# A change to a kernel

A Trainium2 kernel in raw Bass. Each change is traced through the code before it is run; then its result is given, and at the end why.

## The inputs

From the reference program:

~~~python
D_MODEL = 1024
BATCH = 1
SEQ = 256
DEPTH = 2
DEC_BATCH = 8
DEC_SEQ = 1
PAST_LEN = 2048
PAGE_SIZE = 128
POOL_WIDTH = D_MODEL // 2
LRU_WIDTH = D_MODEL - POOL_WIDTH
MIX_WIDTH = POOL_WIDTH + LRU_WIDTH
IN_WIDTH = POOL_WIDTH + 2 * LRU_WIDTH
POOL_WINDOWS = (2, 4, 8, 16)
N_POOL_GROUPS = len(POOL_WINDOWS)
POOL_GROUP_DIM = POOL_WIDTH // N_POOL_GROUPS
POOL_BUF = max(POOL_WINDOWS) - 1
N_LRU_HEADS = 8
LRU_HEAD_DIM = LRU_WIDTH // N_LRU_HEADS
CONV_WIDTH = 4
LRU_C = 8.0
D_FF = 128 * int(round(8 * D_MODEL / 3 / 128))
N_MOD = 9
ALPHA = (2 * DEPTH) ** 0.25
BETA = (8 * DEPTH) ** -0.25
LN_EPS = 1e-5
kernel_name = "hybrid_pool_rglru_macaron_deepnorm_step"
_drawn_inputs = setup_inputs
def setup_inputs(seed: int = 0) -> dict:
    key = jax.random.key(seed)
    ks = jax.random.split(key, 32)
    f32 = jnp.float32
    n = lambda k, s, sc: jax.random.normal(k, s, f32) * sc
    u = jax.random.uniform(ks[20], (DEPTH, LRU_WIDTH), f32, 0.9, 0.999)
    s = u ** (1.0 / LRU_C)
    lam = jnp.log(s) - jnp.log1p(-s)
    return {
        "x_prompt": n(ks[0], (BATCH, SEQ, D_MODEL), 1.0),
        "x_sample": n(ks[1], (DEC_BATCH, DEC_SEQ, D_MODEL), 1.0),
        "state_pool": n(ks[2], (DEPTH, DEC_BATCH, POOL_BUF, POOL_WIDTH), 1.0),
        "state_conv": n(ks[3], (DEPTH, DEC_BATCH, CONV_WIDTH - 1, LRU_WIDTH), 1.0),
        "state_rglru": n(ks[4], (DEPTH, DEC_BATCH, LRU_WIDTH), 0.5),
        "c_prompt": n(ks[5], (BATCH, D_MODEL), 1.0),
        "c_sample": n(ks[6], (DEC_BATCH, D_MODEL), 1.0),
        "w_ada": n(ks[7], (DEPTH, D_MODEL, N_MOD * D_MODEL), 0.1 * D_MODEL ** -0.5),
        "b_ada": n(ks[8], (DEPTH, N_MOD * D_MODEL), 0.01),
        "ffn1_wgu": n(ks[9], (DEPTH, D_MODEL, 2 * D_FF), D_MODEL ** -0.5),
        "ffn1_wdown": n(ks[10], (DEPTH, D_FF, D_MODEL), BETA * D_FF ** -0.5),
        "w_in": n(ks[11], (DEPTH, D_MODEL, IN_WIDTH), D_MODEL ** -0.5),
        "w_out": n(ks[12], (DEPTH, MIX_WIDTH, D_MODEL), BETA * MIX_WIDTH ** -0.5),
        "w_pool": n(ks[13], (DEPTH, N_POOL_GROUPS, POOL_GROUP_DIM, POOL_GROUP_DIM), POOL_GROUP_DIM ** -0.5),
        "pool_scale": 1.0 + n(ks[14], (DEPTH, POOL_WIDTH), 0.1),
        "conv_w": n(ks[15], (DEPTH, CONV_WIDTH, LRU_WIDTH), CONV_WIDTH ** -0.5),
        "conv_b": n(ks[16], (DEPTH, LRU_WIDTH), 0.01),
        "w_rg_a": n(ks[17], (DEPTH, N_LRU_HEADS, LRU_HEAD_DIM, LRU_HEAD_DIM), LRU_HEAD_DIM ** -0.5),
        "b_rg_a": n(ks[18], (DEPTH, LRU_WIDTH), 0.01),
        "w_rg_x": n(ks[19], (DEPTH, N_LRU_HEADS, LRU_HEAD_DIM, LRU_HEAD_DIM), LRU_HEAD_DIM ** -0.5),
        "b_rg_x": n(ks[21], (DEPTH, LRU_WIDTH), 0.01),
        "lru_lambda": lam,
        "ffn2_wgu": n(ks[22], (DEPTH, D_MODEL, 2 * D_FF), D_MODEL ** -0.5),
        "ffn2_wdown": n(ks[23], (DEPTH, D_FF, D_MODEL), BETA * D_FF ** -0.5),
        "ln_g": 1.0 + n(ks[24], (DEPTH, 3, D_MODEL), 0.02),
        "ln_b": n(ks[25], (DEPTH, 3, D_MODEL), 0.02),
    }
def setup_inputs(seed=0):
    import zlib
    import numpy as np
    out = dict(_drawn_inputs(seed))
    spreads = {}
    factors = {'b_rg_a': 26.194, 'b_rg_x': 8.0}
    for name, (base, spread) in spreads.items():
        noise = np.random.default_rng([zlib.crc32(name.encode()), seed]).standard_normal(out[name].shape)
        drawn = base * np.exp(spread * noise) if base else spread * noise
        out[name] = __import__('jax').numpy.asarray(drawn.astype(out[name].dtype))
    for name, factor in factors.items():
        out[name] = (out[name] * factor).astype(out[name].dtype)
    return out
~~~

## The kernel

This version passes the check below. Parts that the changes do not touch are left out, as marked.

~~~python
from contextlib import ExitStack
import concourse.bass as bass
from concourse import mybir
from concourse.alu_op_type import AluOpType as ALU
ACT = mybir.ActivationFunctionType
F32 = mybir.dt.float32
F32R = mybir.dt.float32r
AX_X = mybir.AxisListType.X
P = 128
SLOTS = 3
ADA_SLOTS = 4
WINDOWS = (2, 4, 8, 16)
VECTOR_STEPS = 174
class Own:
    def __init__(self, eng, sem):
        self.eng, self.sem, self.base, self.n = eng, sem, 0, 0
    def did(self, ins):
        ins.then_inc(self.sem, 1)
        self.n += 1
    def wait(self):
        self.eng.wait_ge(self.sem, self.base + self.n)
    def then(self, ins):
        self.did(ins)
        self.wait()
def trunk(nc: bass.Bass, x_prompt, x_sample, state_pool, state_conv, state_rglru, c_prompt, c_sample,
# ... lines 26 to 29 left out
    TP = x_prompt.shape[1]
    B = x_sample.shape[0]
    T = TP + B
    DT = D // P
    FT = ffn1_wdown.shape[1] // P
    WT = pool_scale.shape[1] // P
    BUF = state_pool.shape[2]
    CW = conv_w.shape[1]
# ... lines 38 to 43 left out
    assert (TP, DT, FT, WT, CW, HD, BUF) == (256, 8, 21, 4, 4, 64, 15)
    UP_UNITS, DOWN_UNITS, IN_UNITS, OUT_UNITS = FT, 12, 6, 6
    UNITS = 2 * (UP_UNITS + DOWN_UNITS) + IN_UNITS + OUT_UNITS
    UP = (0, UP_UNITS + DOWN_UNITS + IN_UNITS + OUT_UNITS)
    DOWN = (UP[0] + UP_UNITS, UP[1] + UP_UNITS)
    IN = DOWN[0] + DOWN_UNITS
# ... lines 50 to 56 stand in the diff
    N_PARAM = 17
    with ExitStack() as ctx:
        def sb(name, shape, dt=F32, c=ctx):
            return c.enter_context(nc.sbuf_tensor(name, shape, dt))
# ... lines 61 to 68 left out
        m_hi = sb("m_hi", [P, DT, T], F32R)
        m_lo = sb("m_lo", [P, DT, T], F32R)
# ... lines 71 to 73 left out
        with ExitStack() as c2:
            win_a = sb("win_a", [P, WT, BUF + T], c=c2)
            win_b = sb("win_b", [P, WT, BUF + T], c=c2)
            up = sb("up", [P, WT, BUF + T], c=c2)
            ul = sb("ul", [P, WT, CW - 1 + T], c=c2)
            xc = sb("xc", [P, WT, T], c=c2)
            rg = sb("rg", [P, WT, T], c=c2)
            ig = sb("ig", [P, WT, T], c=c2)
            av = sb("av", [P, WT, T], c=c2)
            tt = sb("tt", [P, WT, T], c=c2)
# ... lines 84 to 94 left out
        zsum = sb("zsum", [P, T])
# ... lines 96 to 106 left out
        inv_head = sb("inv_head", [P, WT, 16])
# ... lines 108 to 114 left out
        us = sb("us", [P, WT, B, BUF + 1])
        uls = sb("uls", [P, WT, B, CW])
        prod = sb("prod", [P, WT, B, CW])
        small = sb("small", [P, WT, B])
        h0 = sb("h0", [P, WT, B])
        wp = sb("wp", [P, WT, P])
        wg = sb("wg", [P, 2, WT, P])
# ... lines 122 to 127 stand in the diff
        pscT, cbT, baT, bxT, lamT = (qT[:, WT * i:WT * (i + 1)] for i in (0, 5, 6, 7, 8))
        cwT = qT[:, WT:5 * WT].rearrange("p (k m) -> p k m", k=CW)
        c8, nc8 = sp[:, 0], sp[:, 1]
# ... lines 131 to 139 left out
        units_done = sem("units_done")
        gate_read = sem("gate_read")
        up_read = sem("up_read")
        pair_read = sem("pair_read")
# ... lines 144 to 149 left out
        m_hi_done = sem("m_hi_done")
        m_ready = sem("m_ready")
# ... lines 152 to 163 left out
        x_ready = sem("x_ready")
        coef_ready = sem("coef_ready")
        sample_full = sem("sample_full")
        in_read = sem("in_read")
        gates_read = sem("gates_read")
        gelu_done = sem("gelu_done")
        xc_ready = sem("xc_ready")
        gate_mm = sem("gate_mm")
        sig_done = sem("sig_done")
        pooled_ready = sem("pooled_ready")
        pool_mm = sem("pool_mm")
        ypool_done = sem("ypool_done")
        decay_done = sem("decay_done")
        ratio_ready = sem("ratio_ready")
        root_done = sem("root_done")
        ylru_done = sem("ylru_done")
        scan_done = sem("scan_done")
        out_read = sem("out_read")
# ... lines 182 to 192 left out
        vector_steps = sem("vector_steps")
# ... lines 194 to 201 left out
        def _(sync):
            with sync.Fori(0, DEPTH) as l:
                def slot_free(unit):
                    sync.wait_ge(lo_split, l * UNITS + unit + 1)
                def load_unit(unit, slot, halves):
                    slot_free(unit)
                    for dst, src in halves:
                        sync.dma_start(dst, src).then_inc(w_landed[slot], 16)
                def tiles(slot, c):
# ... lines 211 to 214 left out
                def load_down(f, pair, third, unit):
                    dst, src = tiles(third, 2 * P), down_view[f][l, third, pair]
                    load_unit(unit, third, [(dst[:, 0:4], src[:, 0:4]), (dst[:, 4:7], src[:, 4:7])])
                def load_ada(v):
                    for c in range(CHUNKS):
                        sync.wait_ge(ada_used, l * (NMOD * CHUNKS) + (v * CHUNKS + c + 1))
                        sync.dma_start(ada_raw[:, c], ada_view[l, v, c]).then_inc(ada_landed[c], 16)
# ... lines 222 to 235 left out
                load_ada(G1)
                load_downs(0, 0, 2)
                load_ada(S2)
# ... lines 239 to 262 stand in the diff
            sync.dma_start(y_prompt.rearrange("o (a p) d -> p (o a) d", p=P), y_rows).then_inc(y_stored, 16)
            sync.dma_start(y_sample.rearrange("b o d -> (b o) d"), ys_rows[:]).then_inc(y_stored, 16)
            sync.wait_ge(y_stored, 32)
        @block.gpsimd
        def _(pool):
# ... lines 268 to 271 left out
            pool.memset(wg[:], 0.0).then_inc(consts, 1)
            for g, w in enumerate(WINDOWS):
                pool.memset(inv_head[:, g, w - 1:16], 1.0 / w).then_inc(consts, 1)
                for t in range(w - 1):
                    pool.memset(inv_head[:, g, t:t + 1], 1.0 / (t + 1)).then_inc(consts, 1)
# ... lines 277 to 284 left out
            with pool.Fori(0, DEPTH) as l:
                def load(dst, src):
                    pool.dma_start(dst, src).then_inc(param_landed, 16)
# ... lines 288 to 304 left out
                pool.dma_start(pool_sample[l, :, 0:BUF - 1], state_pool[l, :, 1:BUF]).then_inc(stored, 16)
                pool.dma_start(conv_sample[l, :, 0:CW - 2], state_conv[l, :, 1:CW - 1]).then_inc(stored, 16)
                for i, (g, b) in enumerate(((last_ln[:, 0], last_ln[:, 1]), (ln_gT[:, 0], ln_bT[:, 0]),
# ... lines 308 to 311 left out
                    for m in range(DT):
                        pool.wait_ge(normed, l * (3 * DT) + (i * DT + m + 1))
                        pool.tensor_tensor(x[:, m], z[:, m], wide(g), ALU.mult).then_inc(x_scaled, 1)
                    for m in range(DT):
                        pool.wait_ge(x_scaled, l * (3 * DT) + (i * DT + m + 1))
                        pool.tensor_tensor(x[:, m], x[:, m], wide(b), ALU.add).then_inc(x_ready, 1)
                pool.wait_ge(rows_ready, (l + 1) * 3)
                for dst, a, b in ((pool_prompt[l, 0], 0, BUF), (pool_sample[l, :, BUF - 1], BUF, BUF + B),
# ... lines 320 to 322 left out
                    pool.dma_start(dst, s_rows[a:b, :]).then_inc(stored, 16)
                pool.wait_ge(stored, (l + 1) * (8 * 16))
        @block.tensor
        def _(pe):
            def transpose_rows(out, rows):
                return pe.transpose(out, rows, ident[0:rows.shape[0], 0:rows.shape[0]])
            pe.wait_ge(consts, 6 + WT + sum(w - 1 for w in WINDOWS))
# ... lines 330 to 334 left out
            for m in range(DT):
# ... lines 336 to 340 left out
                transpose_rows(b[:, TP:T], xs_rows[:, m * P:(m + 1) * P]).then_inc(init_out, 1)
            pe.wait_ge(init_read, 1)
            pe.wait_ge(normed, DT)
            def layer(l):
                def unit_ready(unit):
                    pe.wait_ge(lo_split, l * UNITS + unit + (1 + SLOTS))
# ... lines 347 to 352 left out
                def ada_part(v, h):
                    if h == 0:
                        pe.wait_ge(mod_read, l * NMOD + (v + 1))
                    for c in (2 * h, 2 * h + 1):
                        pe.wait_ge(ada_landed[c], (l * NMOD + (v + 1)) * 16)
                    pe.wait_ge(part_ready, l * (NMOD * HALVES) + (v * HALVES + h + 1))
                    for k in range(DT):
                        for g in range(4):
                            c, a = 2 * h + g // 2, P * (g % 2)
                            mm = pe.matmul(bank[ADA_PART[h]][32 * g:32 * g + 32, 0:P], cT[:, k, :],
                                           ada_raw[:, c, k, a:a + P], start=k == 0, stop=k == DT - 1,
                                           tile_position=(0, 32 * g))
                            if k == DT - 1 and g % 2:
                                mm.then_inc(ada_used, 1)
                def ada_turn(v, h):
                    pe.wait_ge(part_ready, l * (NMOD * HALVES) + (v * HALVES + h + 3))
# ... lines 369 to 379 stand in the diff
                def variance(i):
                    for m in range(DT):
                        if m % 2 == 0:
# ... lines 383 to 395 stand in the diff
                    for third in range(3):
                        unit_ready(half * 6 + (DOWN[f] + 3 * pair + third))
                        pe.wait_ge(h_ready, l * (2 * FT) + (f * FT + 7 * (third + 1) + 1))
                        if third == 0:
                            pe.wait_ge(up_read, l * (2 * FT) + (f * FT + FT - 2 + pair + 3))
                            pe.wait_ge(pair_read, l * 8 + half * 2 + (f * 4 + pair + 1))
# ... lines 402 to 406 left out
                        mm.then_inc(units_done, 1)
                def feed_forward(f, vectors):
                    with pe.Fori(0, UP_UNITS // SLOTS) as r:
                        for j in range(SLOTS):
# ... lines 411 to 417 left out
                            for k in range(DT):
                                if j == 0:
                                    inputs_ready(f * (2 * DT + 2), k)
                                mm = product(bank[2 * j][:, 0:T], *weight(j, k), m_hi[:, k], m_lo[:, k],
                                             k == 0, k == DT - 1)
                            mm.then_inc(gate_done, 1)
                            pe.wait_ge(up_read, turn)
                            for k in range(DT):
# ... lines 426 to 432 stand in the diff
                            if pair == 1:
                                ada(vectors[1])
                    else:
                        with pe.Fori(0, 2) as half:
                            for pair in range(2):
# ... lines 438 to 440 left out
                for m in range(WT):
                    transpose_rows(bank[0][:, m * 120:(m + 1) * 120], s_rows[0:B * BUF, m * P:(m + 1) * P])
                for m in range(WT):
                    transpose_rows(bank[1][:, m * 32:(m + 1) * 32], r_rows[:, m * P:(m + 1) * P])
                transpose_rows(bank[1][:, 128:248], p_rows[0:120, :])
# ... lines 446 to 456 stand in the diff
                                inputs_ready(DT, k)
# ... lines 458 to 480 stand in the diff
                    if i % 3 == 0:
                        inputs_ready(2 * DT, kh)
                    for m in range(n):
                        for k in range(4):
                            mm = product(bank[m0 + m][:, 0:T], *weight(i % SLOTS, k * n + m),
                                         m_hi[:, 4 * kh + k], m_lo[:, 4 * kh + k],
                                         kh == 0 and k == 0, kh == 1 and k == 3)
                    mm.then_inc(units_done, 1)
                def turn_rows():
                    for b, src, a, n in ((2, up, TP, BUF + B), (3, ul, TP, CW - 1 + B), (4, hs, TP - 1, 1 + B)):
# ... lines 491 to 498 stand in the diff
                variance(2)
            with pe.Fori(0, DEPTH) as l:
                layer(l)
            for m in range(DT):
# ... lines 503 to 508 left out
                pe.transpose(b[0:B, TP:TP + P], x[:, m, TP:T], ident[:]).then_inc(fin_out, 1)
        @block.scalar
        def _(act):
# ... lines 512 to 517 left out
            def layer(l):
                def split(unit, rounds, slot):
                    act.wait_ge(w_landed[slot], (l * ROUNDS + rounds + 1) * 32)
                    act.wait_ge(units_done, l * UNITS + unit + 1)
                    act.activation(w_hi[:, slot], raw[:, slot], ACT.Copy).then_inc(hi_split, 1)
                def split_at(unit):
                    split(unit, unit // SLOTS, unit % SLOTS)
                def ada_copy(v, halves=(0, 1)):
                    for h in halves:
                        act.wait_ge(ada_used, l * (NMOD * CHUNKS) + (v * CHUNKS + 2 * h + 2 + ADA_SLOTS))
                        act.activation(part[:, h], bank[ADA_PART[h]][:, 0:P], ACT.Copy).then_inc(part_ready, 1)
                def norm(i, v):
                    act.activation(spare[:], eps[:], ACT.Sqrt)
                    if v is not None:
                        ada_copy(v, (0,))
                    for g in range(DT // 2):
                        act.wait_ge(centred, l * (3 * DT // 2) + (i * DT // 2 + g + 1))
                        act.activation(sq[:, 2 * g:2 * g + 2], z[:, 2 * g:2 * g + 2], ACT.Square).then_inc(squared, 1)
                    if v is not None:
                        ada_copy(v, (1,))
                    act.wait_ge(stat_out, l * 6 + (2 * i + 2))
                    act.activation(rstd[:], bank[VAR][:, 0:T], ACT.Sqrt, bias=eps[:]).then_inc(std_ready, 1)
                def modulate(i):
                    first = (0, DT, 2 * DT + 2)[i]
                    act.wait_ge(coef_ready, l * 3 + (i + 1))
                    for m in range(DT + 1):
                        if m < DT:
                            act.wait_ge(normed, l * (3 * DT) + (i * DT + m + 1))
                            act.activation(sq[:, m, 0:TP], z[:, m, 0:TP], ACT.Identity, scale=coef[:, 0, m, 0:1],
                                           bias=coef[:, 1, m, 0:1]).then_inc(m_full, 1)
                        if m == 0:
                            act.wait_ge(sample_full, l * 3 + (i + 1))
                        else:
                            act.wait_ge(m_full, l * (3 * DT) + (i * DT + m))
                            act.activation(m_hi[:, m - 1], sq[:, m - 1], ACT.Copy).then_inc(m_hi_done, 1)
                def feed_forward(f, vectors):
                    with act.Fori(0, UP_UNITS // SLOTS) as r:
                        for j in range(SLOTS):
# ... lines 556 to 561 left out
                            act.activation(h_hi[:, r * SLOTS + j], h_full[:], ACT.Copy).then_inc(h_hi_done, 1)
                    ada_copy(vectors[0])
                    for i in range(DOWN_UNITS - (2 if f else 0)):
                        split_at(DOWN[f] + i + 2)
                        if i == 1 and f == 0:
                            act.wait_ge(lam_ready, l + 1)
                            act.activation(sp[:, 4], sp[:, 3], ACT.Exp).then_inc(lam_exp, 1)
# ... lines 569 to 571 left out
                ada_copy(S1)
                ada_copy(SC1)
                modulate(0)
                split_at(1)
                feed_forward(0, [G1, S2])
# ... lines 577 to 583 stand in the diff
                        for j in range(2):
# ... lines 585 to 615 stand in the diff
                modulate(2)
                feed_forward(1, [G3])
                norm(2, None)
# ... lines 619 to 621 left out
        def _(dve):
# ... lines 623 to 634 left out
            def layer(l):
                own.base, own.n = l * VECTOR_STEPS + prologue, 0
                def split(unit, slot):
                    dve.wait_ge(hi_split, l * UNITS + unit + 1)
                    dve.tensor_tensor(w_lo[:, slot], raw[:, slot], w_hi[:, slot].bitcast(F32), ALU.subtract)\
                       .then_inc(lo_split, 1)
                def finish_vector(v):
                    dve.wait_ge(mod_out, l * NMOD + (v + 1))
                    turned = bank[ADA_OUT][:, P:3 * P].rearrange("p (m c) -> p m c", c=32)[:, :, 0:C]
                    dve.tensor_tensor(mod[:, v], turned, bias_mod[:, v].unsqueeze(2).broadcast_to([P, DT, C]), ALU.add)\
                       .then_inc(mod_read, 1)
                    if v in (SC1, SC2, SC3):
                        dve.wait_ge(mod_read, l * NMOD + (v + 2))
                        own.did(dve.tensor_scalar(mod[:, v], mod[:, v], 1.0, None, ALU.add))
                    if v in (G1, G2, G3):
                        factor = (1.0 if v == G2 else 0.5) / ALPHA
                        dve.wait_ge(mod_read, l * NMOD + (v + 2))
                        own.did(dve.tensor_scalar(mod[:, v], mod[:, v], factor, factor, ALU.mult, ALU.add))
                def coefficients(shift, scale, g, b):
                    own.wait()
                    g, b = (a.unsqueeze(2).broadcast_to([P, DT, C]) for a in (g, b))
                    own.then(dve.tensor_tensor(coef[:, 1], mod[:, scale], b, ALU.mult))
                    own.did(dve.tensor_tensor(coef[:, 1], coef[:, 1], mod[:, shift], ALU.add))
                    dve.tensor_tensor(coef[:, 0], mod[:, scale], g, ALU.mult).then_inc(coef_ready, 1)
                def modulate_samples(i):
                    dve.wait_ge(coef_ready, l * 3 + (i + 1))
                    own.then(dve.tensor_tensor(sq[:, :, TP:T], z[:, :, TP:T], coef[:, 0, :, 1:C], ALU.mult))
                    dve.tensor_tensor(sq[:, :, TP:T], sq[:, :, TP:T], coef[:, 1, :, 1:C], ALU.add)\
                       .then_inc(sample_full, 1)
                def split_input(i):
                    for m in range(DT):
# ... lines 666 to 672 stand in the diff
                        own.did(dve.scalar_tensor_tensor(z[:, m, 0:TP], bank[b][:, 0:TP], mod[:, gate, m, 0:1],
                                                         x[:, m, 0:TP], ALU.mult, ALU.add))
                        o = dve.tensor_tensor(z[:, m, TP:T], bank[b][:, TP:T], mod[:, gate, m, 1:C], ALU.mult)
                        if (m, b) != tiles[-1]:
                            own.did(o)
                    o.then_inc(read[0], 1)
                    dve.wait_ge(*read)
                    m0, n = tiles[0][0], len(tiles)
# ... lines 681 to 705 stand in the diff
                    for m in range(DT):
                        dve.tensor_tensor(z[:, m, 0:TP], z[:, m, 0:TP], rstd[:, 0:TP], ALU.mult).then_inc(normed, 1)
                        if m == 1 and scale is not None:
                            modulate_samples(i + 1)
                def negative_lambda():
                    own.did(dve.tensor_scalar(sp[:, 2], lamT, -1.0, None, ALU.mult))
                    own.wait()
# ... lines 713 to 729 left out
                def feed_forward(f, gate, between):
                    with dve.Fori(0, UP_UNITS // SLOTS) as r:
                        for j in range(SLOTS):
# ... lines 733 to 735 left out
                            dve.wait_ge(units_done, l * UNITS + r * SLOTS + (UP[f] + j + 1 + SLOTS))
# ... lines 737 to 741 left out
                            dve.tensor_tensor(h_lo[:, r * SLOTS + j], h_full[:],
                                              h_hi[:, r * SLOTS + j].bitcast(F32), ALU.subtract)\
                               .then_inc(h_ready, 1)
# ... lines 745 to 751 stand in the diff
                        if i == 3 and f == 0:
                            softplus()
                        if i == 5 and len(between) > 1:
                            finish_vector(between[1])
                        if i % 3 == 2:
# ... lines 757 to 763 stand in the diff
                own.did(dve.tensor_copy(qT[:], bank[1][:, 248:284]))
                turned = bank[1][:, 0:WT * 32].rearrange("p (m r) -> p m r", r=32)
                for m in range(WT):
                    own.did(dve.tensor_copy(uls[:, m, :, 0:CW - 1],
                                            turned[:, m, 0:B * (CW - 1)].rearrange("p (b t) -> p b t", b=B)))
                dve.tensor_copy(h0[:], turned[:, :, 24:24 + B]).then_inc(prep_read, 1)
# ... lines 770 to 779 left out
                coefficients(S1, SC1, last_ln[:, 0], last_ln[:, 1])
                modulate_samples(0)
                split_input(0)
                dve.wait_ge(x_ready, l * (3 * DT) + DT)
                own.did(dve.tensor_copy(last_ln[:, 0], ln_gT[:, 2]))
# ... lines 785 to 876 stand in the diff
                norm(2)
                assert own.n == VECTOR_STEPS, own.n
            with dve.Fori(0, DEPTH) as l:
# ... lines 880 to 886 left out
            for m in range(DT):
                dve.wait_ge(fin_out, m + 1)
                dve.tensor_copy(y_rows[:, :, m * P:(m + 1) * P], bank[m % 2][:, 0:TP].rearrange("p (a d) -> p a d", a=2))
                dve.tensor_copy(ys_rows[:, m * P:(m + 1) * P], bank[m % 2][0:B, TP:TP + P]).then_inc(fin_read, 1)
# ... lines 891 to 914 left out
~~~

## The check

Each version is built for the chip and then run in the instruction-level simulator with its race detector on. The run must end, and the outputs must be finite and agree with the reference within bounds. A version can fail by a data race, a semaphore race, a deadlock, NaN or inf, wrong values, a read of memory that it has not written, or a refusal by the build. The simulator fills memory that was never written with NaN and refuses most reads of bytes that still belong to an earlier tile. The race detector takes semaphore waits and drains, with what follows from them, as order. Queue order serves between TensorE's matmuls and transposes, except in the row-tile case below; on another engine it does not order a compute instruction's write after an earlier compute instruction's read, whatever the distance. It also counts as data races, when nothing orders them, two engines on one PSUM bank and 32-partition quadrant, reads included; two matmuls from different row tiles of one tiling mode into one bank and quadrant; and two Pool instructions in which different Q7 cores both read or both write the same 16 partitions, the cores being counted from each operand's start partition. A wait on an engine's compute instruction covers its earlier compute instructions. Most reads of SBUF or PSUM bytes last written under another tensor's name are refused, padding included.

## Change 1, to the kernel above

~~~diff
--- before.py
+++ after.py
@@ -50,7 +50,7 @@
     OUT = IN + IN_UNITS
     ROUNDS = UNITS // SLOTS
     assert UNITS % SLOTS == 0
-    OUT_PLAN = [(m, n, kh) for kh in range(2) for m, n in ((0, 3), (3, 3), (6, 2))]
+    OUT_PLAN = [(0, 2, 0), (2, 3, 0), (5, 3, 0), (5, 3, 1), (2, 3, 1), (0, 2, 1)]
     S1, SC1, G1, S2, SC2, G2, S3, SC3, G3 = range(NMOD)
     CHUNKS = 4
     HALVES = 2
@@ -122,6 +122,7 @@
         bank = [ctx.enter_context(nc.psum_tensor(f"bank{i}", [P, 512], F32)) for i in range(8)]
         ADA_PART, ADA_OUT = (6, 7), 6
         MEAN, VAR = 4, 5
+        GATE_BANKS = (2, 3, 4, 5, 0, 1, 2, 3)
         bias_mod = pT[:, 0:NMOD * DT].rearrange("p (v m) -> p v m", v=NMOD)
         ln_gT = pT[:, NMOD * DT:NMOD * DT + 3 * DT].rearrange("p (v m) -> p v m", v=3)
         ln_bT = pT[:, NMOD * DT + 3 * DT:NMOD * DT + 6 * DT].rearrange("p (v m) -> p v m", v=3)
@@ -239,24 +240,24 @@
                 load_downs(0, 2)
                 load_ada(SC2)
                 for i in range(IN_UNITS):
+                    if i == 3:
+                        load_ada(G2)
                     dst = tiles(i % SLOTS, 2 * P)
                     load_unit(IN + i, i % SLOTS, [(dst[:, 4 * k:4 * k + 4], in_view[l, i, :, 4 * k:4 * k + 4])
                                                   for k in range(2)])
-                    if i == 2:
-                        load_ada(G2)
                 for i, (m, n, kh) in enumerate(OUT_PLAN):
+                    if i == 3:
+                        load_ada(S3)
                     dst = raw[:, i % SLOTS, 0:4 * n * P].rearrange("p (k c) -> p k c", c=n * P)
                     load_unit(OUT + i, i % SLOTS,
                               [(dst[:, 2 * k:2 * k + 2],
                                 out_view[l, :, 4 * kh + 2 * k:4 * kh + 2 * k + 2, m * P:(m + n) * P])
                                for k in range(2)])
-                    if i == 0:
-                        load_ada(S3)
                 for j in range(SLOTS):
                     load_gate_up(1, j, UP[1] + j, j)
                 load_ada(SC3)
+                load_ada(G3)
                 load_gate_up_rest(1)
-                load_ada(G3)
                 load_downs(1)
             sync.wait_ge(fin_read, DT)
             y_rows = z[:].rearrange("p m t -> p (m t)")[:, 0:2 * D].rearrange("p (a d) -> p a d", a=2)
@@ -369,11 +370,13 @@
                     mm = pe.transpose(bank[ADA_OUT][:, (h + 1) * P:(h + 2) * P], part[:, h], ident[:])
                     if h:
                         mm.then_inc(mod_out, 1)
-                def ada(v):
-                    ada_part(v, 0)
+                def ada_rest(v):
                     ada_part(v, 1)
                     ada_turn(v, 0)
                     ada_turn(v, 1)
+                def ada(v):
+                    ada_part(v, 0)
+                    ada_rest(v)
                 def mean(i):
                     pe.wait_ge(sums_ready, l * 3 + (i + 1))
                     pe.matmul(bank[MEAN][:, 0:T], mean_w[:], zsum[:], start=True, stop=True).then_inc(stat_out, 1)
@@ -383,13 +386,12 @@
                             pe.wait_ge(squared, l * (3 * DT // 2) + (i * DT // 2 + m // 2 + 1))
                         mm = pe.matmul(bank[VAR][:, 0:T], mean_w[:], sq[:, m], start=m == 0, stop=m == DT - 1)
                     mm.then_inc(stat_out, 1)
-                def norm_beside(i, v):
+                def norm_beside(i, v, after):
                     ada_part(v, 0)
                     mean(i)
-                    ada_part(v, 1)
+                    ada_rest(v)
                     variance(i)
-                    ada_turn(v, 0)
-                    ada_turn(v, 1)
+                    ada_part(after, 0)
                 def inputs_ready(first, k):
                     pe.wait_ge(m_ready, l * (3 * DT + 2) + (first + k + 1))
                 def down_pair(f, half, pair):
@@ -426,7 +428,10 @@
                                 mm = product(bank[2 * j + 1][:, 0:T], *weight(j, DT + k), m_hi[:, k], m_lo[:, k],
                                              k == 0, k == DT - 1)
                             mm.then_inc(units_done, 1)
-                    ada(vectors[0])
+                    if f:
+                        ada_rest(vectors[0])
+                    else:
+                        ada(vectors[0])
                     if len(vectors) > 1:
                         for pair in range(4):
                             down_pair(f, pair // 2, pair % 2)
@@ -446,11 +451,23 @@
                 transpose_rows(bank[1][:, 248:284], q_rows[0:36, :]).then_inc(prep_out, 1)
                 ada(SC1)
                 feed_forward(0, [G1, S2])
-                norm_beside(0, SC2)
+                norm_beside(0, SC2, G2)
+                def recurrence_gates():
+                    pe.wait_ge(xc_ready, l + 1)
+                    pe.wait_ge(in_read, l * 4 + 4)
+                    for i, b in enumerate(GATE_BANKS):
+                        if i >= 6:
+                            pe.wait_ge(sig_done, l * (2 * WT) + i - 5)
+                        pe.matmul(bank[b][:, 0:T], wg[:, i // WT, i % WT, :], xc[:, i % WT, :],
+                                  start=True, stop=True).then_inc(gate_mm, 1)
                 for u in range(IN_UNITS):
+                    if u == 4:
+                        ada_rest(G2)
+                        recurrence_gates()
+                        pe.wait_ge(sig_done, (l + 1) * (2 * WT))
                     unit_ready(IN + u)
-                    if u >= 3:
-                        pe.wait_ge(in_read, l * 4 + (u - 2))
+                    if u == 3:
+                        pe.wait_ge(in_read, l * 4 + 1)
                     for i in range(2):
                         for k in range(DT):
                             if u == 0 and i == 0:
@@ -458,23 +475,15 @@
                             mm = product(bank[2 * (u % 3) + i][:, 0:T], *weight(u % SLOTS, 2 * k + i),
                                          m_hi[:, k], m_lo[:, k], k == 0, k == DT - 1)
                     mm.then_inc(units_done, 1)
-                ada(G2)
-                pe.wait_ge(xc_ready, l + 1)
-                pe.wait_ge(in_read, l * 4 + 4)
-                pe.wait_ge(gates_read, l * 2 + 2)
-                gate_bank = (0, 1, 2, 3, 4, 5, 0, 1)
-                for i in range(2 * WT):
-                    if i >= 6:
-                        pe.wait_ge(sig_done, l * (2 * WT) + i - 5)
-                    pe.matmul(bank[gate_bank[i]][:, 0:T], wg[:, i // WT, i % WT, :], xc[:, i % WT, :],
-                              start=True, stop=True).then_inc(gate_mm, 1)
                 pe.wait_ge(pooled_ready, l + 1)
                 for g in range(WT):
-                    pe.wait_ge(sig_done, l * (2 * WT) + 3 + g)
-                    pe.matmul(bank[2 + g][:, 0:T], wp[:, g, :], z[:, g, :], start=True, stop=True)\
+                    if g == 2:
+                        pe.wait_ge(gates_read, l * 2 + 1)
+                    pe.matmul(bank[g][:, 0:T], wp[:, g, :], z[:, g, :], start=True, stop=True)\
                       .then_inc(pool_mm, 1)
                 ada(S3)
                 pe.wait_ge(ypool_done, l * WT + WT)
+                pe.wait_ge(gates_read, l * 2 + 2)
                 pe.wait_ge(mod_read, l * NMOD + (S3 + 2))
                 for i, (m0, n, kh) in enumerate(OUT_PLAN):
                     unit_ready(OUT + i)
@@ -491,8 +500,8 @@
                         for m in range(WT):
                             t = pe.transpose(bank[b][0:n, m * P:(m + 1) * P], src[:, m, a:a + n], ident[:])
                         t.then_inc(rows_out, 1)
-                pe.wait_ge(out_read, l * 3 + 3)
-                norm_beside(1, SC3)
+                pe.wait_ge(out_read, l * 3 + 1)
+                norm_beside(1, SC3, G3)
                 turn_rows()
                 feed_forward(1, [G3])
                 mean(2)
@@ -577,7 +586,26 @@
                 norm(0, SC2)
                 modulate(1)
                 for i in range(IN_UNITS):
+                    if i == 4:
+                        ada_copy(G2)
+                        for n, gb in enumerate(GATE_BANKS):
+                            act.wait_ge(gate_mm, l * (2 * WT) + n + 1)
+                            dst, b = ((rg, baT), (ig, bxT))[n // WT]
+                            m = n % WT
+                            act.activation(dst[:, m], bank[gb][:, 0:T], ACT.Sigmoid,
+                                           bias=b[:, m:m + 1]).then_inc(sig_done, 1)
                     split_at(IN + i + 2)
+                    if i == 4:
+                        act.wait_ge(sig_done, (l + 1) * (2 * WT))
+                        for m in range(WT):
+                            act.activation(tt[:, m], rg[:, m], ACT.Tanh, scale=c8[:, m:m + 1])\
+                               .then_inc(decay_done, 1)
+                        for m in range(WT):
+                            act.activation(av[:, m], rg[:, m], ACT.Exp, scale=nc8[:, m:m + 1])\
+                               .then_inc(decay_done, 1)
+                    if i == 5:
+                        act.wait_ge(ratio_ready, l + 1)
+                        act.activation(rg[:], tt[:], ACT.Sqrt).then_inc(root_done, 1)
                     if i >= 4:
                         act.wait_ge(x_ready, l * (3 * DT) + 2 * DT)
                         act.wait_ge(units_done, l * UNITS + IN + i + 1 + SLOTS)
@@ -585,31 +613,18 @@
                             o = act.activation(z[:, WT + 2 * (i - 4) + j], bank[2 * (i % 3) + j][:, 0:T],
                                                ACT.Copy)
                         o.then_inc(gates_read, 1)
-                ada_copy(G2)
-                for i in range(2 * WT):
-                    act.wait_ge(gate_mm, l * (2 * WT) + i + 1)
-                    dst, b = ((rg, baT), (ig, bxT))[i // WT]
-                    m = i % WT
-                    act.activation(dst[:, m], bank[(0, 1, 2, 3, 4, 5, 0, 1)[i]][:, 0:T], ACT.Sigmoid,
-                                   bias=b[:, m:m + 1]).then_inc(sig_done, 1)
                 for g in range(WT):
                     act.wait_ge(pool_mm, l * WT + g + 1)
-                    act.activation(z[:, g], bank[2 + g][:, 0:T], ACT.Copy, scale=pscT[:, g:g + 1])\
+                    act.activation(z[:, g], bank[g][:, 0:T], ACT.Copy, scale=pscT[:, g:g + 1])\
                        .then_inc(ypool_done, 1)
                 act.wait_ge(ypool_done, (l + 1) * WT)
                 act.activation(m_hi[:, 0:WT], z[:, 0:WT], ACT.Copy).then_inc(m_hi_done, 1)
-                ada_copy(S3)
-                act.wait_ge(sig_done, (l + 1) * (2 * WT))
-                for m in range(WT):
-                    act.activation(tt[:, m], rg[:, m], ACT.Tanh, scale=c8[:, m:m + 1]).then_inc(decay_done, 1)
-                for m in range(WT):
-                    act.activation(av[:, m], rg[:, m], ACT.Exp, scale=nc8[:, m:m + 1]).then_inc(decay_done, 1)
-                act.wait_ge(ratio_ready, l + 1)
-                act.activation(rg[:], tt[:], ACT.Sqrt).then_inc(root_done, 1)
                 act.wait_ge(gates_read, l * 2 + 2)
                 act.activation(z[:, WT:], z[:, WT:], ACT.Gelu_apprx_tanh).then_inc(gelu_done, 1)
+                ada_copy(S3, (0,))
                 act.wait_ge(ylru_done, l + 1)
                 act.activation(m_hi[:, WT:], z[:, WT:], ACT.Copy).then_inc(m_hi_done, 1)
+                ada_copy(S3, (1,))
                 for i in range(OUT_UNITS):
                     split_at(OUT + i + 2)
                 norm(1, SC3)
@@ -666,7 +681,7 @@
                         dve.wait_ge(m_hi_done, l * (3 * DT + 2) + (m + 1 + (0, DT, 2 * DT + 2)[i]))
                         dve.tensor_tensor(m_lo[:, m], sq[:, m], m_hi[:, m].bitcast(F32), ALU.subtract)\
                            .then_inc(m_ready, 1)
-                def residual(tiles, gate, read):
+                def residual(tiles, gate, read, first, last):
                     own.wait()
                     for m, b in tiles:
                         dve.wait_ge(x_ready, l * (3 * DT) + ({G1: 0, G2: DT, G3: 2 * DT}[gate] + m + 1))
@@ -681,25 +696,27 @@
                     own.then(dve.tensor_tensor(z[:, m0:m0 + n, TP:T], z[:, m0:m0 + n, TP:T],
                                                x[:, m0:m0 + n, TP:T], ALU.add))
                     for m, _ in tiles:
-                        if m == 0:
-                            own.then(dve.tensor_copy(zsum[:], z[:, 0]))
-                        elif m < DT - 1:
+                        if m == first:
+                            own.then(dve.tensor_copy(zsum[:], z[:, m]))
+                        elif m != last:
                             own.then(dve.tensor_tensor(zsum[:], zsum[:], z[:, m], ALU.add))
                         else:
                             dve.tensor_tensor(zsum[:], zsum[:], z[:, m], ALU.add).then_inc(sums_ready, 1)
-                def norm(i, shift=None, scale=None):
+                def norm(i, shift=None, scale=None, unit=None):
                     dve.wait_ge(stat_out, l * 6 + (2 * i + 1))
                     for g in range(DT // 2):
                         a = 2 * g
                         dve.tensor_tensor(z[:, a:a + 2], z[:, a:a + 2],
                                           bank[MEAN][:, 0:T].unsqueeze(1).broadcast_to([P, 2, T]),
                                           ALU.subtract).then_inc(centred, 1)
+                    if unit is not None:
+                        split(unit, unit % SLOTS)
+                    if scale is not None:
+                        finish_vector(scale)
+                        coefficients(shift, scale, ln_gT[:, i], ln_bT[:, i])
                     dve.wait_ge(centred, (l * 3 + (i + 1)) * (DT // 2))
                     dve.wait_ge(std_ready, l * 3 + (i + 1))
                     own.did(dve.reciprocal(rstd[:], rstd[:]))
-                    if scale is not None:
-                        finish_vector(scale)
-                        coefficients(shift, scale, ln_gT[:, i], ln_bT[:, i])
                     own.wait()
                     own.then(dve.tensor_tensor(z[:, :, TP:T], z[:, :, TP:T],
                                                rstd[:, TP:T].unsqueeze(1).broadcast_to([P, DT, B]), ALU.mult))
@@ -745,7 +762,7 @@
                     finish_vector(between[0])
                     for i in range(DOWN_UNITS):
                         n = DOWN[f] + i + 2
-                        if n < UNITS:
+                        if n < UNITS and i < DOWN_UNITS - 1:
                             split(n, n % SLOTS)
                         if i == 0 and f == 0:
                             negative_lambda()
@@ -757,7 +774,7 @@
                             pair = i // 3
                             dve.wait_ge(units_done, l * UNITS + (DOWN[f] + i + 1 + SLOTS))
                             residual([(2 * pair + i, 2 * (pair % 2) + i) for i in range(2)], gate,
-                                     (pair_read, l * 8 + (f * 4 + pair + 1 + 2)))
+                                     (pair_read, l * 8 + (f * 4 + pair + 1 + 2)), 0, DT - 1)
                 split(0, 0)
                 dve.wait_ge(prep_out, l + 1)
                 own.did(dve.tensor_copy(pT[:], bank[1][:, 128:248]))
@@ -785,92 +802,99 @@
                 own.did(dve.tensor_copy(last_ln[:, 1], ln_bT[:, 2]))
                 split(1, 1)
                 feed_forward(0, G1, [G1, S2])
-                norm(0, S2, SC2)
+                norm(0, S2, SC2, IN + 1)
                 split_input(1)
                 own.did(dve.memset(up[:, :, 0:BUF], 0.0))
                 own.did(dve.memset(ul[:, :, 0:CW - 1], 0.0))
-                for i in range(IN_UNITS - 1):
+                def convolve():
+                    for m in range(WT):
+                        own.did(dve.tensor_scalar(xc[:, m, 0:TP], ul[:, m, 0:TP], cwT[:, 0, m:m + 1], cbT[:, m:m + 1],
+                                                  ALU.mult, ALU.add))
+                    own.did(dve.tensor_copy(uls[:, :, :, CW - 1], ul[:, :, CW - 1 + TP:]))
+                    own.wait()
+                    for k in range(1, CW):
+                        for m in range(WT):
+                            own.did(dve.scalar_tensor_tensor(xc[:, m, 0:TP], ul[:, m, k:k + TP], cwT[:, k, m:m + 1],
+                                                             xc[:, m, 0:TP], ALU.mult, ALU.add))
+                        own.wait()
+                    taps = cwT.rearrange("p k m -> p m k").unsqueeze(2).broadcast_to([P, WT, B, CW])
+                    own.then(dve.tensor_tensor(prod[:], uls[:], taps, ALU.mult))
+                    own.then(dve.tensor_reduce(small[:], prod[:], AX_X, ALU.add))
+                    dve.tensor_tensor(xc[:, :, TP:T], small[:], cbT.unsqueeze(2).broadcast_to([P, WT, B]), ALU.add)\
+                       .then_inc(xc_ready, 1)
+                def windows():
+                    dve.wait_ge(x_ready, l * (3 * DT) + 2 * DT)
+                    own.then(dve.tensor_tensor(win_a[:, :, 1:TP + BUF], up[:, :, 1:TP + BUF], up[:, :, 0:TP + BUF - 1],
+                                               ALU.add))
+                    for g, (dst, src) in ((1, (win_b, win_a)), (2, (win_a, win_b)), (3, (win_b, win_a))):
+                        w = WINDOWS[g]
+                        own.then(dve.tensor_tensor(dst[:, g:WT, w - 1:TP + BUF], src[:, g:WT, w - 1:TP + BUF],
+                                                   src[:, g:WT, w // 2 - 1:TP + BUF - w // 2], ALU.add))
+                    own.did(dve.tensor_copy(us[:, :, :, BUF], up[:, :, BUF + TP:]))
+                    for g, w in enumerate(WINDOWS):
+                        own.did(dve.scalar_tensor_tensor(z[:, g, 0:TP], (win_a, win_b)[g % 2][:, g, BUF:BUF + TP], 1.0 / w,
+                                                         up[:, g, BUF:BUF + TP], ALU.mult, ALU.subtract))
+                    own.wait()
+                    for g, w in enumerate(WINDOWS):
+                        own.did(dve.tensor_tensor(z[:, g, 0:16], (win_a, win_b)[g % 2][:, g, BUF:BUF + 16],
+                                                  inv_head[:, g], ALU.mult))
+                        own.did(dve.tensor_reduce(small[:, g], us[:, g, :, BUF + 1 - w:BUF + 1], AX_X, ALU.add))
+                    own.wait()
+                    own.did(dve.tensor_tensor(z[:, 0:WT, 0:16], z[:, 0:WT, 0:16], up[:, :, BUF:BUF + 16], ALU.subtract))
+                    for g, w in enumerate(WINDOWS):
+                        o = dve.scalar_tensor_tensor(z[:, g, TP:T], small[:, g], 1.0 / w, us[:, g, :, BUF],
+                                                     ALU.mult, ALU.subtract)
+                        if g < WT - 1:
+                            own.did(o)
+                    o.then_inc(pooled_ready, 1)
+                for i in range(4):
                     split(IN + i + 2, (IN + i + 2) % SLOTS)
-                    if i < 4:
-                        dve.wait_ge(units_done, l * UNITS + (IN + i + 1 + SLOTS))
-                        dst, pad = ((up, BUF), (ul, CW - 1))[i // 2]
-                        m = 2 * (i % 2)
-                        own.did(dve.tensor_copy(dst[:, m, pad:pad + T], bank[2 * (i % 3)][:, 0:T]))
-                        dve.tensor_copy(dst[:, m + 1, pad:pad + T], bank[2 * (i % 3) + 1][:, 0:T])\
-                           .then_inc(in_read, 1)
+                    dve.wait_ge(units_done, l * UNITS + (IN + i + 1 + SLOTS))
+                    dst, pad = ((up, BUF), (ul, CW - 1))[i // 2]
+                    m = 2 * (i % 2)
+                    own.did(dve.tensor_copy(dst[:, m, pad:pad + T], bank[2 * (i % 3)][:, 0:T]))
+                    dve.tensor_copy(dst[:, m + 1, pad:pad + T], bank[2 * (i % 3) + 1][:, 0:T])\
+                       .then_inc(in_read, 1)
+                    if i == 2:
+                        windows()
                 dve.wait_ge(in_read, l * 4 + 4)
-                for m in range(WT):
-                    own.did(dve.tensor_scalar(xc[:, m, 0:TP], ul[:, m, 0:TP], cwT[:, 0, m:m + 1], cbT[:, m:m + 1],
-                                              ALU.mult, ALU.add))
-                own.did(dve.tensor_copy(uls[:, :, :, CW - 1], ul[:, :, CW - 1 + TP:]))
-                own.wait()
-                for k in range(1, CW):
-                    for m in range(WT):
-                        own.did(dve.scalar_tensor_tensor(xc[:, m, 0:TP], ul[:, m, k:k + TP], cwT[:, k, m:m + 1],
-                                                         xc[:, m, 0:TP], ALU.mult, ALU.add))
-                    own.wait()
-                taps = cwT.rearrange("p k m -> p m k").unsqueeze(2).broadcast_to([P, WT, B, CW])
-                own.then(dve.tensor_tensor(prod[:], uls[:], taps, ALU.mult))
-                own.then(dve.tensor_reduce(small[:], prod[:], AX_X, ALU.add))
-                dve.tensor_tensor(xc[:, :, TP:T], small[:], cbT.unsqueeze(2).broadcast_to([P, WT, B]), ALU.add)\
-                   .then_inc(xc_ready, 1)
-                split(OUT + 1, (OUT + 1) % SLOTS)
+                convolve()
                 finish_vector(G2)
-                dve.wait_ge(x_ready, l * (3 * DT) + 2 * DT)
-                own.then(dve.tensor_tensor(win_a[:, :, 1:TP + BUF], up[:, :, 1:TP + BUF], up[:, :, 0:TP + BUF - 1],
-                                           ALU.add))
-                for g, (dst, src) in ((1, (win_b, win_a)), (2, (win_a, win_b)), (3, (win_b, win_a))):
-                    w = WINDOWS[g]
-                    own.then(dve.tensor_tensor(dst[:, g:WT, w - 1:TP + BUF], src[:, g:WT, w - 1:TP + BUF],
-                                               src[:, g:WT, w // 2 - 1:TP + BUF - w // 2], ALU.add))
-                own.did(dve.tensor_copy(us[:, :, :, BUF], up[:, :, BUF + TP:]))
-                for g, w in enumerate(WINDOWS):
-                    own.did(dve.scalar_tensor_tensor(z[:, g, 0:TP], (win_a, win_b)[g % 2][:, g, BUF:BUF + TP], 1.0 / w,
-                                                     up[:, g, BUF:BUF + TP], ALU.mult, ALU.subtract))
-                own.wait()
-                for g, w in enumerate(WINDOWS):
-                    own.did(dve.tensor_tensor(z[:, g, 0:16], (win_a, win_b)[g % 2][:, g, BUF:BUF + 16],
-                                              inv_head[:, g], ALU.mult))
-                    own.did(dve.tensor_reduce(small[:, g], us[:, g, :, BUF + 1 - w:BUF + 1], AX_X, ALU.add))
-                own.wait()
-                own.did(dve.tensor_tensor(z[:, 0:WT, 0:16], z[:, 0:WT, 0:16], up[:, :, BUF:BUF + 16], ALU.subtract))
-                for g, w in enumerate(WINDOWS):
-                    o = dve.scalar_tensor_tensor(z[:, g, TP:T], small[:, g], 1.0 / w, us[:, g, :, BUF],
-                                                 ALU.mult, ALU.subtract)
-                    if g < WT - 1:
-                        own.did(o)
-                o.then_inc(pooled_ready, 1)
                 dve.wait_ge(sig_done, (l + 1) * (2 * WT))
                 own.did(dve.tensor_tensor(ig[:], ig[:], xc[:], ALU.mult))
-                dve.wait_ge(m_hi_done, l * (3 * DT + 2) + (2 * DT + 1))
-                dve.tensor_tensor(m_lo[:, 0:WT], z[:, 0:WT], m_hi[:, 0:WT].bitcast(F32), ALU.subtract)\
-                   .then_inc(m_ready, 1)
-                finish_vector(S3)
+                split(OUT, OUT % SLOTS)
                 dve.wait_ge(decay_done, (l + 1) * (2 * WT))
                 own.then(dve.tensor_tensor(rg[:], av[:], av[:], ALU.mult))
                 dve.scalar_tensor_tensor(tt[:], rg[:], 1.0, tt[:], ALU.add, ALU.mult).then_inc(ratio_ready, 1)
                 own.did(dve.tensor_tensor(hs[:, :, TP:T], av[:, :, TP:T], h0[:], ALU.mult))
+                split(OUT + 1, (OUT + 1) % SLOTS)
                 dve.wait_ge(root_done, l + 1)
                 own.then(dve.tensor_tensor(ig[:], ig[:], rg[:], ALU.mult))
                 for m in range(WT):
                     own.did(dve.tensor_tensor_scan(hs[:, m, 0:TP], av[:, m, 0:TP], ig[:, m, 0:TP], 0.0,
                                                    ALU.mult, ALU.add))
                 own.then(dve.tensor_tensor(hs[:, :, TP:T], hs[:, :, TP:T], ig[:, :, TP:T], ALU.add))
+                own.wait()
+                dve.wait_ge(m_hi_done, l * (3 * DT + 2) + (2 * DT + 1))
+                dve.tensor_tensor(m_lo[:, 0:WT], z[:, 0:WT], m_hi[:, 0:WT].bitcast(F32), ALU.subtract)\
+                   .then_inc(m_ready, 1)
                 dve.wait_ge(gelu_done, l + 1)
                 dve.tensor_tensor(z[:, WT:], z[:, WT:], hs[:], ALU.mult).then_inc(ylru_done, 1)
                 dve.wait_ge(m_hi_done, l * (3 * DT + 2) + (2 * DT + 2))
                 dve.tensor_tensor(m_lo[:, WT:], z[:, WT:], m_hi[:, WT:].bitcast(F32), ALU.subtract)\
                    .then_inc(m_ready, 1)
+                finish_vector(S3)
                 for i, (m0, n, kh) in enumerate(OUT_PLAN):
-                    split(OUT + i + 2, (OUT + i + 2) % SLOTS)
                     if kh:
                         dve.wait_ge(units_done, l * UNITS + (OUT + i + 1 + SLOTS))
-                        residual([(m, m) for m in range(m0, m0 + n)], G2, (out_read, l * 3 + (i - 2)))
+                        residual([(m, m) for m in range(m0, m0 + n)], G2, (out_read, l * 3 + (i - 2)), 5, 1)
+                    if i < OUT_UNITS - 1:
+                        split(OUT + i + 2, (OUT + i + 2) % SLOTS)
                 def turn_rows():
                     for i, (b, n) in enumerate(((2, BUF + B), (3, CW - 1 + B), (4, 1 + B))):
                         dve.wait_ge(rows_out, l * 3 + i + 1)
                         dve.tensor_copy(s_rows[32 * i:32 * i + n, :], bank[b][0:n, :]).then_inc(rows_ready, 1)
-                norm(1, S3, SC3)
+                norm(1, S3, SC3, UP[1] + 1)
                 split_input(2)
                 turn_rows()
                 feed_forward(1, G3, [G3])
~~~

### Trace

Step 1. The hunks in order.
- `OUT_PLAN`: six out units become (0,2),(2,3),(5,3) for kh 0, then (5,3),(2,3),(0,2) for kh 1.
- `GATE_BANKS` = (2,3,4,5,0,1,2,3).
- Sync: G2 loads before IN+3, S3 before OUT+3, G3 before the rest of the gate/up loads.
- PE: `ada` is split into part 0 and `ada_rest`. `norm_beside` finishes vector v and starts `after`. The recurrence gates move to u == 4. The pool matmuls go to banks 0 to 3. `out_read` waits for 1.
- ACT: sigmoids, tanh/exp and sqrt move into the IN loop; S3 copies are split.
- DVE: `residual` takes first/last, `norm` takes a unit, the splits move, and `windows()` runs at i == 2 of the IN loop, before `convolve()`.

Step 2. Split sequence. Units are UP 0–20, DOWN 21–32, IN 33–38, OUT 39–44, UP[1] 45. DVE's DOWN loop for i = 0..10 splits 23..33, and `norm(0, S2, SC2, IN + 1)` splits 34. The loop of four splits 35..38. Then `split(OUT)` and `split(OUT + 1)` give 39 and 40, the OUT loop for i = 0..4 gives 41..45, and `norm(1, ...)` gives 46. For f = 1 the test `n < UNITS` already stops at i = 9. None is skipped or doubled.

Step 3. Own count against 174. `residual` has three out calls, with 3, 3 and 2 tiles in another order. One zsum operation out of eight skips `own` (m == 1 instead of 7). `windows` and `convolve` contain the old operations, and splits and waits do not count. The total stands. For zsum, m == 5 is visited first and m == 1 last, so the sum covers all eight.

Step 4. Is there a deadlock in `norm_beside(0, SC2, G2)`? `ada_part(G2, 0)` waits on `mod_read` for SC2. DVE's `finish_vector(SC2)` needs both turns, hence both ACT copies. ACT takes half 1 after the squares, which need only `centred`, hence the mean; PE issued the mean before `ada_rest`. `split(IN+1)` needs a hi split that ACT made in its DOWN loop. The chain advances. Bank 6 is free by then, since `mod_read` is raised by DVE's read of it and `part_ready` by ACT's.

Step 5. Loads. `load_ada(S3)` before OUT+3 waits for G2's chunks, used in `norm_beside` and at u == 4. OUT..OUT+2 before it need lo splits 36..38, which DVE makes at i = 1..3. G3 waits for SC3's chunks, used in `norm_beside(1)`, which needs no later gate/up load. No cycle there.

Step 6. Gates. Banks 2,3,4,5,0,1 were last read under `in_read` 1..4, and `pe.wait_ge(in_read, l * 4 + 4)` covers them. For i = 6, 7 `sig_done` 1 and 2 free banks 2 and 3. Unit u = 4 writes banks 2,3 after all eight sigmoids, u = 5 writes 4,5. Pool matmuls in 0,1 follow the sigmoids, and 2,3 follow `gates_read` 1. Out banks 4,5 wait on `gates_read` 2, and 6,7 on S3's `mod_read`. No bank is shared between engines here.

Step 7. ACT and DVE handshakes around the gates. ACT at i == 4 takes sigmoids, split(OUT), then tanh and exp. DVE splits OUT before waiting for `decay_done`, raises `ratio_ready`, then splits OUT+1. ACT's split OUT+1 needs only PE's IN+4. Then comes the sqrt. The S3 copy of half 0 precedes the `ylru_done` wait and half 1 follows; DVE finishes S3 after both `m_lo` writes, and PE waits for it before the out units. All of it moves.

Step 8. The OUT phase. `out_read` 1 covers m = 5..7, so banks 5, 6 and 7. The mean's bank 4 waits `sums_ready`, raised after every residual, and the reads of banks 0..4 end before that. This closes on `pe.wait_ge(sums_ready, l * 3 + (i + 1))`.

Step 9. `windows()` reads all of `up[:, :, ...]` in its first instruction. Who wrote `up`, and what orders that read? At i = 0 `own.did(dve.tensor_copy(dst[:, m, ...` writes up[:, 0], and the second copy writes up[:, 1] with `.then_inc(in_read, 1)`. At i = 1 the copies write up[:, 2] and up[:, 3] alike. The memset of the pad is an `own.did`. All three are DVE writes read by DVE.

The waits that DVE makes before the read, at i = 2, are: `hi_split` for IN+4, `units_done` for IN+2, and `x_ready` for 2*DT. There is no `own.wait()` and no wait on `in_read` between the copies and
`own.then(dve.tensor_tensor(win_a[:, :, 1:TP + BUF], up[:, :, 1:TP + BUF], ...`.
`own.then` waits after the instruction, not before it.

Step 10. Could a cross-engine chain carry the order? `units_done` for IN+2 follows PE's unit 2, and PE waits on `in_read` only `if u == 3`. Unit 2 depends on lo_split of IN+2, which DVE issues at i = 0 ahead of the up copies. `hi_split` for IN+4 needs PE's IN+1 and a load that waits lo_split of IN+1, made in `norm`. `x_ready` 2*DT comes from Pool after `normed` of norm(0), earlier still. None of them follows an up copy.

Before the change the same block stood after `dve.wait_ge(in_read, l * 4 + 4)` and the `own.wait()` calls of the convolution. The wait stays, but now below the loop, in front of `convolve()` only.

Step 11. Does queue order serve? The Trainium skill's VectorE page says that DRAIN does not make a same-engine read after write safe, and that the back end also wants a semaphore there. It measured that one intervening DVE operation removes staleness; here the i = 2 split and two ul copies lie between. So the numbers may be right, but the check's order consists of semaphore waits and drains, with queue order granted to TensorE only. The read of up[:, 2] and up[:, 3] is therefore unordered after their writes, in each layer on every schedule.

Step 12. Remaining places. `convolve` writes `small` after the windows' last reads; its `own.wait()` calls lie after them and cover them. z[:, 0:WT] is written after `x_ready`, which covers Pool's reads; ACT's reads precede the `m_hi_done` waits of `split_input`. m_lo and m_hi are rewritten only after `pool_mm`, hence after PE's IN units.

Step 13. Weighing. Splits, counts, banks and handshakes close. The one open place is the first `win_a` instruction, whose reads of `up` have lost their wait. The forecast is a data race on `up` in DVE, first met in layer 0. The doubt is whether the detector grants a DVE read order behind a write a few instructions earlier.

Verdict before the run: it fails with a data race (chance of passing: 17 in 100).

### Result

The version failed with a data race.

~~~text
RaceCondition: Single-core race (core 0)
READ(up) without proper synchronization with prior op WRITE(up) which is DVE instruction #200, but this READ is only synchronized with DVE instructions through #199.
Prior Instruction I-5476 : DVE TensorCopy wait:S[units_done]>=R[DVE_tmp_5473] out=[dt.float32@up_set+15:[[1116, 128], [1, 264]]] in=[dt.float32@bank0_set:[[512, 128], [1, 264]]]  update:S[vector_steps]++1
Current Instruction I-5495 : DVE TensorTensor wait:S[x_ready]>=R[DVE_tmp_5492] out=[dt.float32@win_a_set+1:[[1116, 128], [279, 4], [1, 270]]] in=[dt.float32@up_set+1:[[1116, 128], [279, 4], [1, 270]], dt.float32@up_set:[[1116, 128], [279, 4], [1, 270]]] op=AluOpType.add  update:S[vector_steps]++1
~~~

## Trying a fix

Step 9 found it. Prior DVE #200 is the i = 0 copy, bank0 to `up_set+15`; order reaches #199 only. The current read is the first `win_a` addition. A repair must wait after the copies; `own.wait()` heading `windows()` counts the later i = 2 `ul` copy, covering all four.

~~~diff
--- before.py
+++ after.py
@@ -824,4 +824,5 @@
                        .then_inc(xc_ready, 1)
                 def windows():
+                    own.wait()
                     dve.wait_ge(x_ready, l * (3 * DT) + 2 * DT)
                     own.then(dve.tensor_tensor(win_a[:, :, 1:TP + BUF], up[:, :, 1:TP + BUF], up[:, :, 0:TP + BUF - 1],
~~~

The count awaited includes the first `ul` copy at i = 2, which follows both `up` copies of i = 0 and i = 1, so those raising `in_read` are covered as well. No step is added, so 174 stands, and only finished DVE work is awaited, so no cycle arises. `convolve` keeps its own waits, and `z` is guarded by `x_ready`. The remaining risk is a second fault in the large reordering of banks and handshakes that this race hid. Chance of passing: 84 in 100.

The patched version passed the check.

The run confirms that `own.wait()` at the head of `windows()` closes the reported read and that the rest of the change stands in the simulator; the patched version was not run on a chip. It cures the fault. It asks slightly more than needed, since `windows()` does not read the first `ul` copy that it also waits for. `dve.wait_ge(in_read, l * 4 + 2)` at the same place would name only the `up` copies; that form was not run.

## Why change 1 failed

Waits make order in DVE, queue order does not: the check's statement grants queue order to TensorE only. Before the change, `dve.wait_ge(in_read, l * 4 + 4)` and the convolution's `own.wait()` calls protected the block. Harm on a chip is not shown. The Trainium skill's VectorE page calls such a read unsafe, yet measured that one intervening DVE operation removes the staleness; three stand here.

The trace in hindsight. The forecast was right. Steps 9 and 10 decided it: `own.then` waits only afterwards, and the `units_done` chain stops at the split issued before the `up` copies.

One clause is false: step 10 says that PE waits on `in_read` only `if u == 3`, but `recurrence_gates()` also waits on it, at u == 4, as step 6 quotes. That wait comes after unit 2 as well, so the conclusion of step 10 stands.

The doubt left in step 13, whether the detector grants a DVE read order behind a write a few instructions earlier, is settled: it does not.

To carry over. When a block of VectorE work is moved ahead of a wait in the same queue, list the bytes that the block reads and writes. Check that a wait or a drain still orders each such access after the earlier accesses that conflict with it, even when VectorE itself made them.
